# A change to a kernel

A Trainium2 kernel in Tile for eight cores. Each change is traced through the code before it is run; then its result is given, and at the end why.

## The inputs

From the reference program:

~~~python
D_MODEL = 1024
BATCH = 1
SEQ = 2048
DEPTH = 1
CHUNK = 64
LRU_WIDTH = 512
LRU_HEADS = 8
LRU_HEAD_DIM = LRU_WIDTH // LRU_HEADS
LRU_CONV_WIDTH = 4
LRU_C = 8.0
GMLP_WIDTH = 512
GMLP_GROUPS = 4
GMLP_GROUP_DIM = GMLP_WIDTH // GMLP_GROUPS
GMLP_BLOCK = 128
MIX_WIDTH = LRU_WIDTH + GMLP_WIDTH
IN_COLS = 2 * LRU_WIDTH + 2 * GMLP_WIDTH
D_FF = 3 * D_MODEL
FFN_CONV_WIDTH = 3
N_MOD = 6
EPS = 1e-6
kernel_name = "hybrid_rglru_gmlp_convffn_block"
_first_inputs = setup_float32
_narrow_inputs = setup_float32
~~~

The reference program's inputs, by name, type and shape, before any split over the cores:

~~~text
x: bfloat16 [1, 2048, 1024]
c: bfloat16 [1, 1024]
w_ada: bfloat16 [1, 1024, 6144]
b_ada: bfloat16 [1, 6144]
g_mix_pre: bfloat16 [1, 1024]
g_mix_post: bfloat16 [1, 1024]
w_in: bfloat16 [1, 1024, 2048]
conv_w: bfloat16 [1, 4, 512]
conv_b: bfloat16 [1, 512]
w_rgate: bfloat16 [1, 8, 64, 64]
b_rgate: bfloat16 [1, 8, 64]
w_igate: bfloat16 [1, 8, 64, 64]
b_igate: bfloat16 [1, 8, 64]
lru_a: bfloat16 [1, 512]
v_norm_g: bfloat16 [1, 512]
v_norm_b: bfloat16 [1, 512]
w_spatial: bfloat16 [1, 4, 128, 128]
b_spatial: bfloat16 [1, 4, 128]
g_lru_out: bfloat16 [1, 512]
g_gmlp_out: bfloat16 [1, 512]
w_out: bfloat16 [1, 1024, 1024]
g_ffn_pre: bfloat16 [1, 1024]
g_ffn_post: bfloat16 [1, 1024]
w_up: bfloat16 [1, 1024, 6144]
ffn_conv_w: bfloat16 [1, 3, 6144]
ffn_conv_b: bfloat16 [1, 6144]
w_down: bfloat16 [1, 3072, 1024]
~~~

## The kernel

This version passes the check below. Parts that the changes do not touch are left out, as marked.

~~~python
import contextlib
from concourse import bass, mybir
from concourse.libnrt import (
    TRN2_NUM_CORES_PER_NODE,
    PhysicalAddress,
    get_dma_mask_from_physical,
    logical_to_physical_core_id,
)
from concourse.masks import make_identity
AF = mybir.ActivationFunctionType
OP = mybir.AluOpType
F32 = mybir.dt.float32
BF = mybir.dt.bfloat16
AX = mybir.AxisListType
ET = mybir.EngineType
EPS = 1e-6
ALL8 = ("core_a", "core_b", "hbm")
EARLY = 8
def input_shard_spec():
    return {"c": (None, ALL8), "w_ada": (None, ALL8, None)}
def kernel(tc, ins, outs):
    nc = tc.nc
    ins = {k: v[:] for k, v in ins.items()}
    out = outs[0][:][0]
    x = ins["x"][0]
    groups = [list(range(8))]
    w_in, w_out, w_up, w_down = (ins[k][0] for k in ("w_in", "w_out", "w_up", "w_down"))
    w_ada = ins["w_ada"][0]
    sync_dep = mybir.DependencyInfo(mybir.DependencyClass.Sync, mybir.DependencyReason.DATA)
    with (
        tc.sbuf_pool(name="const", bufs=1) as cp,
        tc.sbuf_pool(name="ring", bufs=8) as wp,
        tc.sbuf_pool(name="work", bufs=2) as tp,
        tc.psum_pool(name="ps", bufs=8) as pp,
        contextlib.ExitStack() as stack,
        tc.manual_schedule(engines={ET.PE, ET.Activation, ET.DVE, ET.Pool, ET.SP}),
    ):
        mp = stack.enter_context(tc.sbuf_pool(name="mid", bufs=1))
        def ps(shape=(128, 512), dt=F32):
            return pp.tile(list(shape), dt, tag="ps", name="ps")
        def rows(ap):
            return ap.flatten().rearrange("(r p) -> r p", p=128)
        V, A, P, T = nc.vector, nc.scalar, nc.gpsimd, nc.tensor
        flight = []
        def stream(dst, src, after=None):
            d = nc.sync.dma_start(out=dst, in_=src)
            if len(flight) >= 3:
                tc.add_manual_dep(d.ins, flight[-3], sync_dep, reason="bounded queue")
            if after is not None:
                tc.add_manual_dep(d.ins, after, sync_dep, reason="after a send")
            flight.append(d.ins.name)
        def kmaj(w, c0, after=None, nm="wk"):
            t = wp.tile([128, 8, 512], BF, tag="w", name=nm)
            src = w[:, c0 : c0 + 512].rearrange("(k p) c -> p k c", p=128)
            stream(t[:, 0:4, :], src[:, 0:4, :])
            stream(t[:, 4:8, :], src[:, 4:8, :], after)
            return t
        def rmaj(w, r0, after=None, nm="wr"):
            t = wp.tile([128, 4, 1024], BF, tag="w", name=nm)
            src = w[r0 : r0 + 512, :].rearrange("(k p) c -> p k c", p=128)
            stream(t[:, 0:2, :], src[:, 0:2, :])
            stream(t[:, 2:4, :], src[:, 2:4, :], after)
            return t
        ones = cp.tile([128, 512], BF, name="ones")
        V.memset(ones[:], 1.0)
        la = cp.tile([128, 4], BF, name="la")
        A.dma_start(out=la[:], in_=ins["lru_a"][0].rearrange("(b p) -> p b", p=128))
        dum = cp.tile([128, 1], F32, name="dum")
        A.activation(dum[:], ones[:, 0:1], AF.Tanh)
        c_t = cp.tile([128, 1], BF, name="c_t")
        nc.sync.dma_start(out=c_t[:], in_=ins["c"].rearrange("a p -> p a"))
        ada01 = mp.tile([128, 2048], BF, tag="m4a", name="ada01")
        nc.sync.dma_start(out=ada01[:, 0:1024], in_=w_ada[:, 0:1024])
        xb = cp.tile([128, 2, 1024], BF, name="xb")
        xh = mp.tile([4, 1024], BF, name="xh")
        spid = nc.sync.partition_id()
        nc.sync.dma_start(out=xh[:], in_=x[bass.ds((spid * 256 + 2044) % 2048, 4), :])
        for t in (1, 0):
            nc.sync.dma_start(out=xb[:, t, :], in_=x[bass.ds(spid * 256 + t * 128, 128), :])
        nc.sync.dma_start(out=ada01[:, 1024:2048], in_=w_ada[:, 1024:2048])
        def rowset(names, eng, nm):
            n = sum(k for _, k in names)
            t = mp.tile([n, 128], BF, name=nm)
            off, pos = {}, 0
            for name, k in names:
                eng.dma_start(out=t[pos : pos + k, :], in_=rows(ins[name]))
                off[name] = pos
                pos += k
            return t, off
        pE, offE = rowset(
            [("b_ada", 48), ("g_mix_pre", 8), ("conv_w", 16), ("conv_b", 4), ("b_rgate", 4), ("b_igate", 4)], P, "pE"
        )
        parts, everys = [], []
        for i, n in enumerate((16, 8, 24)):
            parts.append(cp.tile([128, n], F32, name=f"part{i}"))
            everys.append(cp.tile([128, 8, n], F32, name=f"every{i}"))
        class Gather:
            def __init__(self, dst, name):
                self.dst = dst
                self.ctx = tc.collective(replica_groups=groups, shared_outs=[dst], sems=1, stream=name)
                self.cc = self.ctx.__enter__()
            def send(self, src):
                cc = self.cc
                (recv,) = cc.sems
                inc = cc.remote_dma_broadcast_einops(self.dst, src, remote_sem=recv, repeat="R p f -> S p R f")
                cc.wait_inc(recv, inc, acquire=[self.dst])
                self.ctx.__exit__(None, None, None)
        x_mod0 = Gather(everys[0][:], "mod0")
        ident = cp.tile([128, 128], BF, name="ident")
        make_identity(nc, ident[:])
        mhalf = cp.tile([128, 2], F32, name="mhalf")
        V.memset(mhalf[:], -0.5)
        mrow = cp.tile([128, 8], F32, name="mrow")
        V.memset(mrow[:], 1.0)
        V.memset(mrow[:, 0:1], 0.0)
        cA = cp.tile([128, 4, 9], F32, name="cA")
        cH = cp.tile([128, 4, 9], F32, name="cH")
        V.memset(cA[:], 0.0)
        V.memset(cH[:], 0.0)
        hall = cp.tile([128, 9, 16], BF, name="hall")
        V.memset(hall[:, 0, :], 0.0)
        wg = []
        for nm in ("w_rgate", "w_igate"):
            t = cp.tile([128, 4, 128], BF, name="bd_" + nm)
            V.memset(t[:], 0.0)
            wg.append(t)
        zeros = mp.tile([128, 256], F32, name="zeros")
        V.memset(zeros[:], 0.0)
        vpid = V.partition_id()
        mask = cp.tile([128, 1], F32, name="mask")
        V.tensor_copy(out=mask[:], in_=mrow[:, bass.ds(vpid, 1)])
        def tiny(nm, n=1, p=128, bufs=2):
            return tp.tile([p, n], F32, tag=nm, name=nm, bufs=bufs)
        def pw(dst, src):
            n = src.shape[-1]
            P.tensor_tensor(out=dst, in0=src, in1=mhalf[: src.shape[0], 0:n], op=OP.pow)
        def keep_busy(n):
            pw_ = ps()
            for _ in range(n):
                T.matmul(pw_[:], lhsT=ones[:, 0:128], rhs=ones[:], start=True, stop=True)
        keep_busy(10)
        cth = cp.tile([128, 1], F32, name="cth")
        A.activation(cth[:], c_t[:], AF.Tanh, scale=0.5)
        chalf = cp.tile([128, 1], F32, name="chalf")
        V.tensor_scalar(out=chalf[:], in0=c_t[:], scalar1=0.5, scalar2=None, op0=OP.mult)
        cact = cp.tile([128, 1], BF, name="cact")
        V.scalar_tensor_tensor(out=cact[:], in0=cth[:], scalar=1.0, in1=chalf[:], op0=OP.add, op1=OP.mult)
        def mod_mm(pm, src, b0, b1):
            for b in range(b0, b1):
                T.matmul(pm[:, b : b + 1], lhsT=src[:, b * 128 : (b + 1) * 128], rhs=cact[:], start=True, stop=True)
# ... lines 151 to 155 left out
        ab = cp.tile([128, 4], F32, name="ab")
        e = cp.tile([128, 4], F32, name="e")
        d = cp.tile([128, 4], F32, name="d")
        s = cp.tile([128, 4], F32, name="s")
        s2 = cp.tile([128, 4], F32, name="s2")
        acc = cp.tile([128, 4], F32, name="acc")
        relu = cp.tile([128, 4], F32, name="relu")
        sp = cp.tile([128, 4], F32, name="sp")
        sp2 = cp.tile([128, 4], F32, name="sp2")
        spm4 = cp.tile([128, 4], F32, name="spm4")
        def softplus():
# ... lines 167 to 181 left out
            )
            yield V.tensor_scalar(out=sp2[:], in0=sp[:], scalar1=2.0, scalar2=None, op0=OP.mult)
            yield V.tensor_scalar(out=spm4[:], in0=sp[:], scalar1=-4.0, scalar2=None, op0=OP.mult)
        soft = softplus()
        def step(n):
            for _ in range(n):
                next(soft, None)
        xn = mp.tile([128, 2, 1024], BF, tag="m4b", name="xn")
        scr = tp.tile([128, 1024], BF, tag="scq", name="scq")
        xhs = mp.tile([4, 1024], BF, name="xhs")
        sah, sch, rh = tiny("sah"), tiny("sch"), tiny("rh")
        A.activation(ab[:], la[:], AF.Abs)
        A.activation(e[:], ab[:], AF.Exp, scale=-1.0)
        step(8)
        A.activation(xhs[:], xh[:], AF.Square, accum_out=sah[0:4])
        V.tensor_scalar(out=sch[0:4], in0=sah[0:4], scalar1=1024 * EPS, scalar2=None, op0=OP.add)
        pw(rh[0:4], sch[0:4])
        rx = {}
        sums = {t: (tiny("sa"), tiny("sb"), tiny("sc"), tiny("r")) for t in (1, 0)}
        for t in (1, 0):
            sa, sb, sc, r = sums[t]
            A.activation(scr[:, 0:512], xb[:, t, 0:512], AF.Square, accum_out=sa[:])
            V.scalar_tensor_tensor(
                out=scr[:, 512:1024], in0=xb[:, t, 512:1024], scalar=1.0, in1=xb[:, t, 512:1024],
                op0=OP.mult, op1=OP.mult, accum_out=sb[:],
            )
            step(1)
            V.tensor_scalar(out=sc[:], in0=sb[:], scalar1=sa[:], scalar2=1024 * EPS, op0=OP.add, op1=OP.add)
            pw(r[:], sc[:])
            rx[t] = r
            if t == 1:
                V.tensor_scalar(
                    out=xhs[:], in0=xh[:], scalar1=rh[0:4], scalar2=32.0, op0=OP.mult, op1=OP.mult
                )
        p0_copy = A.copy(parts[0][:], pm0[:, 0:16]).ins.name
        x_mod0.send(parts[0][:])
        x_mod1 = Gather(everys[1][:], "mod1")
        V.tensor_scalar(out=xn[:, 1, :], in0=xb[:, 1, :], scalar1=rx[1][:], scalar2=32.0, op0=OP.mult, op1=OP.mult)
        V.tensor_scalar(out=xn[:, 0, :], in0=xb[:, 0, :], scalar1=rx[0][:], scalar2=32.0, op0=OP.mult, op1=OP.mult)
        cE = cp.tile([128, 84], F32, name="cE")
        ptE = ps((128, 84), BF)
        banks = [ps((128, 3, 260), BF) for _ in range(3)]
        def bank(k, lo, hi):
            return banks[k // 3][:, k % 3, lo:hi]
        def transp(t):
            for k in range(8):
                T.transpose(bank(k, 4 + t * 128, 132 + t * 128), xn[:, t, k * 128 : (k + 1) * 128], ident[:])
        for k in range(8):
            T.transpose(bank(k, 0, 4), xhs[:, k * 128 : (k + 1) * 128], ident[0:4, 0:4])
        transp(1)
        T.transpose(ptE[:], pE[:], ident[0:84, 0:84])
        sh1 = cp.tile([128, 16], F32, name="sh1")
        V.tensor_reduce(out=sh1[:], in_=everys[0][:].rearrange("p r f -> p f r"), axis=AX.X, op=OP.add)
        V.tensor_copy(out=cE[:], in_=ptE[:])
        def colE(name, i=0, n=1):
            return cE[:, offE[name] + i : offE[name] + i + n]
        keep_busy(1)
        transp(0)
        keep_busy(2)
        dconv = mp.tile([128, 4, 4, 128], BF, name="dconv")
        def diag(b, eng):
            for k in range(4):
                w = colE("conv_w", 4 * k + b)
                if eng is V:
                    V.tensor_scalar(out=dconv[:, b, k, :], in0=ident[:], scalar1=w, scalar2=None, op0=OP.mult)
                else:
                    A.activation(dconv[:, b, k, :], ident[:], AF.Copy, scale=w)
        S1 = cp.tile([128, 8], F32, name="S1")
        V.tensor_tensor(out=sh1[:], in0=sh1[:], in1=colE("b_ada", 0, 16), op=OP.add)
        V.scalar_tensor_tensor(
            out=S1[:], in0=sh1[:, 8:16], scalar=1.0, in1=colE("g_mix_pre", 0, 8), op0=OP.add, op1=OP.mult
        )
        hT = mp.tile([128, 8, 288], BF, name="hT")
        def modulate(eng, dst, src, k, S, sh):
            if eng is V:
                V.tensor_scalar(
                    out=dst, in0=src, scalar1=S[:, k : k + 1], scalar2=sh[:, k : k + 1], op0=OP.mult, op1=OP.add
                )
            else:
                A.activation(dst, src, AF.Identity, scale=S[:, k : k + 1], bias=sh[:, k : k + 1])
        KORD = (0, 3, 1, 2, 4, 5, 6, 7)
# ... lines 263 to 266 left out
        hb = cp.tile([128, 8], F32, name="hb")
        V.tensor_scalar(out=hb[:], in0=colE("b_rgate", 0, 8), scalar1=0.5, scalar2=None, op0=OP.mult)
# ... lines 269 to 271 left out
        win = {}
        t = wp.tile([128, 8, 512], BF, tag="w", name="win0")
# ... lines 274 to 277 left out
        win[0] = t
# ... lines 279 to 282 left out
        ada2 = mp.tile([128, 1024], BF, name="ada2")
        stream(ada2[:], w_ada[:, 2048:3072])
        win[3] = kmaj(w_in, 1536, None, "win3")
        win[2] = kmaj(w_in, 1024, None, "win2")
        win[1] = kmaj(w_in, 512, None, "win1")
        wout = {}
        wout[0] = rmaj(w_out, 0, None, "wout0")
        wsp = mp.tile([128, 4, 128], BF, name="wsp")
        P.dma_start(out=wsp[:], in_=ins["w_spatial"][0].rearrange("g i j -> i g j"))
        vnb = mp.tile([128, 512], BF, name="vnb")
        P.dma_start(out=vnb[:], in_=ins["v_norm_b"].broadcast_to([128, 512]))
        bsp = mp.tile([1, 512], BF, name="bsp")
        P.dma_start(out=bsp[:], in_=ins["b_spatial"].rearrange("a g i -> a (g i)"))
# ... lines 296 to 299 left out
        pb = mp.tile([96, 128], BF, name="pb")
        pc = mp.tile([96, 128], BF, name="pc")
        fcw = rows(ins["ffn_conv_w"])
        P.dma_start(out=pb[:], in_=fcw[0:96, :])
        P.dma_start(out=pc[0:48, :], in_=fcw[96:144, :])
        P.dma_start(out=pc[48:96, :], in_=rows(ins["ffn_conv_b"]))
        av = mp.tile([128, 4, 256], F32, name="av")
        qv = mp.tile([128, 4, 256], F32, name="qv")
        hl = mp.tile([128, 4, 256], F32, name="hl")
        Ac = mp.tile([128, 4, 256], F32, name="Ac")
        carry = cp.tile([128, 2, 4], F32, name="carry")
        pz, zbs, pxs, xcbs, pgs, tis = {}, {}, {}, {}, {}, {}
        def z_mm(b, lo=0, hi=8):
            if lo == 0:
                pz[b] = ps((128, 259))
            for k in KORD[lo:hi]:
                T.matmul(
                    pz[b][:], lhsT=win[0][:, k, b * 128 : (b + 1) * 128], rhs=hT[:, k, 29:288],
                    start=(k == 0), stop=(k == 7),
                )
        def z_out(b):
            zbs[b] = tp.tile([128, 259], BF, tag="zb", name="zb", bufs=3)
            V.tensor_copy(out=zbs[b][:], in_=pz[b][:])
            V.tensor_scalar(out=zbs[b][:, 0:3], in0=zbs[b][:, 0:3], scalar1=mask[:], scalar2=None, op0=OP.mult)
        def conv_mm(b):
            pxs[b] = ps((128, 256))
            for k in range(4):
                T.matmul(
                    pxs[b][:], lhsT=dconv[:, b, k, :], rhs=zbs[b][:, k : k + 256], start=(k == 0), stop=(k == 3)
                )
        def conv_out(b):
            xcbs[b] = tp.tile([128, 256], BF, tag="xcb", name="xcb", bufs=4)
            V.tensor_scalar(out=xcbs[b][:], in0=pxs[b][:], scalar1=colE("conv_b", b), scalar2=None, op0=OP.add)
        def gates_mm(b):
            pgs[b] = ps((128, 2, 256))
            for i in range(2):
                T.matmul(pgs[b][:, i, :], lhsT=wg[i][:, b, :], rhs=xcbs[b][:], start=True, stop=True)
        def gate_act(b):
            tr = pgs[b][:, 0, :]
            A.activation(hl[:, b, :], pgs[b][:, 1, :], AF.Tanh, scale=0.5, bias=hb[:, 4 + b : 5 + b])
            A.activation(tr, tr, AF.Tanh, scale=0.5, bias=hb[:, b : b + 1])
            A.activation(av[:, b, :], tr, AF.Exp, scale=spm4[:, b : b + 1], bias=spm4[:, b : b + 1])
            A.activation(qv[:, b, :], tr, AF.Tanh, scale=sp2[:, b : b + 1], bias=sp2[:, b : b + 1])
        def gate_in(b):
            V.scalar_tensor_tensor(
                out=hl[:, b, :], in0=hl[:, b, :], scalar=1.0, in1=xcbs[b][:], op0=OP.add, op1=OP.mult
            )
        def gate_vec(b):
            V.scalar_tensor_tensor(
                out=hl[:, b, :], in0=av[:, b, :], scalar=1.0, in1=hl[:, b, :], op0=OP.add, op1=OP.mult
            )
        def decay_scan(b):
            V.tensor_tensor_scan(
                out=Ac[:, b, :], data0=av[:, b, :], data1=zeros[:], initial=1.0, op0=OP.mult, op1=OP.add
            )
        uT = mp.tile([128, 2, 4, 128], BF, name="uT")
        gT = mp.tile([128, 2, 4, 128], BF, name="gT")
        vn = mp.tile([128, 2, 512], BF, name="vn")
        pv, pu, pg = {}, {}, {}
        def v_mm(t, k0=0, k1=8):
            if k0 == 0:
                pv[t] = ps()
            for k in range(k0, k1):
                T.matmul(
                    pv[t][:], lhsT=hT[:, k, 32 + t * 128 : 160 + t * 128], rhs=win[3][:, k, :],
                    start=(k == 0), stop=(k == 7),
                )
        def c_mm(dst, t, w):
            dst[t] = ps((128, 4, 128))
            for b in range(4):
                for k in range(8):
                    T.matmul(
                        dst[t][:, b, :], lhsT=w[:, k, b * 128 : (b + 1) * 128],
                        rhs=hT[:, k, 32 + t * 128 : 160 + t * 128], start=(k == 0), stop=(k == 7),
                    )
        def colL(name, i=0, n=1):
            return cL[:, offL[name] + i : offL[name] + i + n]
        wsT = mp.tile([128, 4, 128], BF, name="wsT")
        Tb = mp.tile([128, 4, 128], F32, name="Tb")
        cL = cp.tile([128, 36], F32, name="cL")
        fcol = cp.tile([128, 192], F32, name="fcol")
        call = cp.tile([128, 8, 8], F32, name="call")
        z_mm(0)
        z_mm(1)
        z_out(0)
        z_mm(2, 0, 4)
        conv_mm(0)
        z_out(1)
        conv_out(0)
        z_mm(2, 4, 8)
        gates_mm(0)
        conv_mm(1)
        gate_act(0)
        diag(3, V)
        conv_out(1)
        z_mm(3, 0, 4)
        gates_mm(1)
        z_out(2)
# ... lines 398 to 420 left out
        V.tensor_copy(out=parts[1][:], in_=pm1[:, 0:8])
# ... lines 422 to 428 left out
        V.tensor_copy(out=wsT[:], in_=ptW[:])
# ... lines 430 to 433 left out
        V.tensor_copy(out=cL[:], in_=ptL[:])
# ... lines 435 to 437 left out
        for b in range(0, 4, 2):
            A.activation(qv[:, b : b + 2, :], qv[:, b : b + 2, :], AF.Sqrt, scale=0.25)
        A.copy(fcol[:], pt[:])
        V.tensor_copy(out=carry[:, 0, :], in_=Ac[:, :, 255])
        pT = ps((128, 4, 128))
        for g in range(4):
            T.matmul(pT[:, g, :], lhsT=vnb[:, g * 128 : (g + 1) * 128], rhs=wsT[:, g, :], start=True, stop=False)
            T.matmul(pT[:, g, :], lhsT=ones[0:1, 0:128], rhs=bsp[:, g * 128 : (g + 1) * 128], start=False, stop=True)
        c_mm(pu, 1, win[2])
        v_mm(0)
        def bx(b):
            V.tensor_tensor(out=hl[:, b, :], in0=hl[:, b, :], in1=qv[:, b, :], op=OP.mult)
        def state_scan(b):
            V.tensor_tensor_scan(
                out=hl[:, b, :], data0=av[:, b, :], data1=hl[:, b, :], initial=0.0, op0=OP.mult, op1=OP.add
            )
        bx(0)
        bx(1)
        state_scan(0)
        bx(2)
        state_scan(1)
        bx(3)
        state_scan(2)
        state_scan(3)
        h_copy = V.tensor_copy(out=carry[:, 1, :], in_=hl[:, :, 255]).ins.name
        c_mm(pg, 1, win[1])
        c_mm(pu, 0, win[2])
        c_mm(pg, 0, win[1])
        gcs = {}
        def mod_cols(i, b0, n, name):
            m = cp.tile([128, n], F32, name=name)
            V.tensor_reduce(out=m[:], in_=everys[i][:].rearrange("p r f -> p f r"), axis=AX.X, op=OP.add)
            V.tensor_tensor(out=m[:], in0=m[:], in1=colE("b_ada", b0, n), op=OP.add)
            return m
        def gate_cols(nm, m):
            gcs[nm] = cp.tile([128, 8], BF, name="gc" + nm)
            V.scalar_tensor_tensor(
                out=gcs[nm][:], in0=m, scalar=32.0, in1=colL(nm, 0, 8), op0=OP.mult, op1=OP.mult
            )
        def gate_rows(nm, G):
            for half in range(2):
                pG = ps()
                for k in range(4):
                    kk = half * 4 + k
                    T.matmul(
                        pG[:, k * 128 : (k + 1) * 128], lhsT=gcs[nm][:, kk : kk + 1].broadcast_to([128, 128]),
                        rhs=ident[:], start=True, stop=True,
                    )
                A.copy(G[:, half * 512 : (half + 1) * 512], pG[:])
        gv, mv, rvs = {}, {}, {}
        def v_stats(t):
            gv[t] = tp.tile([128, 512], F32, tag="gv", name="gv")
            A.activation(gv[t][:], pv[t][:], AF.Gelu_apprx_tanh)
            st = tp.tile([128, 6], F32, tag="st", name="st")
            V.bn_stats(out=st[:], in_=gv[t][:])
            mv[t] = tp.tile([128, 2], F32, tag="mv", name="mv")
            V.bn_aggr(out=mv[t][:], in_=st[:])
            ve = tiny("ve")
            V.tensor_scalar(out=ve[:], in0=mv[t][:, 1:2], scalar1=EPS, scalar2=None, op0=OP.add)
            rvs[t] = tiny("rv")
            pw(rvs[t][:], ve[:])
        def v_norm(t):
            V.tensor_scalar(
                out=vn[:, t, :], in0=gv[t][:], scalar1=mv[t][:, 0:1], scalar2=rvs[t][:], op0=OP.subtract, op1=OP.mult
            )
        yb = mp.tile([128, 8, 2, 128], BF, tag="m4b", name="yb")
        ysq = mp.tile([128, 8, 2, 128], BF, tag="m4a", name="ysq")
        hin = cp.tile([128, 4], F32, name="hin")
        sms = {}
        def gmlp_mm(t):
            sms[t] = ps((128, 4, 128))
            for g in range(4):
                T.matmul(
                    sms[t][:, g, :], lhsT=vn[:, t, g * 128 : (g + 1) * 128], rhs=wsT[:, g, :], start=True, stop=True
                )
        def gmlp(t):
            sm = tp.tile([128, 4, 128], BF, tag="h", name="sm")
            for g in range(4):
                V.scalar_tensor_tensor(
                    out=sm[:, g, :], in0=sms[t][:, g, :], scalar=colL("v_norm_g", g), in1=Tb[:, g, :],
                    op0=OP.mult, op1=OP.add,
                )
            V.tensor_tensor(out=yb[:, 4:8, t, :], in0=sm[:], in1=uT[:, t], op=OP.mult)
            A.activation(ysq[:, 4:8, t, :], yb[:, 4:8, t, :], AF.Square)
        def lru_out(t):
            h = tp.tile([128, 4, 128], BF, tag="h", name="h")
            for b in range(4):
                V.scalar_tensor_tensor(
                    out=h[:, b, :], in0=Ac[:, b, t * 128 : t * 128 + 128], scalar=hin[:, b : b + 1],
                    in1=hl[:, b, t * 128 : t * 128 + 128], op0=OP.mult, op1=OP.add,
                )
            V.tensor_tensor(out=yb[:, 0:4, t, :], in0=h[:], in1=gT[:, t], op=OP.mult)
            A.activation(ysq[:, 0:4, t, :], yb[:, 0:4, t, :], AF.Square)
        x_carry.send(carry[:].rearrange("p a b -> p (a b)"))
        x_mod2 = Gather(everys[2][:], "mod2")
        wout[1] = rmaj(w_out, 512, h_copy, "wout1")
        ada35 = wp.tile([128, 3072], BF, tag="w", name="ada35")
        stream(ada35[:], w_ada[:, 3072:6144])
        wup = {}
        for j in range(6):
            for q in range(2):
                wup[j, q] = kmaj(w_up, q * 3072 + j * 512, None, "wup")
        wdn = [rmaj(w_down, j * 512, None, "wdn") for j in range(6)]
        def row_scale(eng, part, b):
            g = colL(("g_lru_out", "g_gmlp_out")[part], b)
            if eng is V:
                V.tensor_scalar(out=wout[part][:, b, :], in0=wout[part][:, b, :], scalar1=g, scalar2=None, op0=OP.mult)
            else:
                A.activation(wout[part][:, b, :], wout[part][:, b, :], AF.Copy, scale=g)
        v_stats(1)
        A.activation(gT[:, 1], pg[1][:], AF.Gelu_apprx_tanh)
        A.activation(uT[:, 1], pu[1][:], AF.Gelu_apprx_tanh)
        row_scale(A, 0, 0)
        row_scale(A, 0, 1)
        A.copy(Tb[:], pT[:])
        v_norm(1)
        cS = cp.tile([128, 4, 9], F32, name="cS")
        V.tensor_copy(out=cA[:, :, 1:9], in_=call[:, :, 0:4].rearrange("p r b -> p b r"))
        V.tensor_copy(out=cH[:, :, 1:9], in_=call[:, :, 4:8].rearrange("p r b -> p b r"))
        def fl(t):
            return t[:].rearrange("p b r -> p (b r)")
        V.tensor_tensor_scan(out=fl(cS), data0=fl(cA), data1=fl(cH), initial=0.0, op0=OP.mult, op1=OP.add)
        V.tensor_copy(out=hin[:].unsqueeze(2), in_=cS[:, :, bass.ds(vpid, 1)])
        gmlp_mm(1)
        row_scale(A, 0, 2)
        lru_out(1)
        row_scale(V, 0, 3)
        gmlp(1)
        v_stats(0)
        A.activation(uT[:, 0], pu[0][:], AF.Gelu_apprx_tanh)
        A.activation(gT[:, 0], pg[0][:], AF.Gelu_apprx_tanh)
        for b in range(4):
            row_scale(V, 1, b)
        md1 = mod_cols(1, 16, 8, "md1")
        gate_cols("g_mix_post", md1[:])
        x2 = cp.tile([128, 2, 1024], F32, name="x2")
        xn2 = cp.tile([128, 2, 1024], BF, name="xn2")
        h2T = cp.tile([128, 8, 288], BF, name="h2T")
        wo = {}
        def wo_mm(t, part):
            if t not in wo:
                wo[t] = (ps((128, 2)), {})
            pss, banks_ = wo[t]
            for half in range(2):
                p_ = ps()
                for b in range(4):
                    T.matmul(
                        p_[:], lhsT=yb[:, part * 4 + b, t, :],
                        rhs=wout[part][:, b, half * 512 : half * 512 + 512], start=(b == 0), stop=(b == 3),
                    )
                banks_[part, half] = p_
                if half == 0:
                    for b in range(4):
                        T.matmul(
                            pss[:, part : part + 1], lhsT=ysq[:, part * 4 + b, t, :], rhs=ones[:, 0:1],
                            start=(b == 0), stop=(b == 3),
                        )
        H = (slice(0, 512), slice(512, 1024))
        def wo_norm(t, G, p0, p1):
            pss, banks_ = wo[t]
            yo = tp.tile([128, 1024], BF, tag="yob", name="yo")
            yq = tp.tile([128, 1024], BF, tag="yq", name="yq")
            ss = tiny("ss", 2)
            rys = {}
            def ry_of(part):
                ssy, rys[part] = tiny(f"ssy{part}"), tiny(f"ry{part}")
                V.tensor_scalar(
                    out=ssy[:], in0=pss[:, part : part + 1], scalar1=1.0 / 512, scalar2=EPS, op0=OP.mult, op1=OP.add
                )
                pw(rys[part][:], ssy[:])
            ry_of(p0)
            for half in range(2):
                A.activation(yo[:, H[half]], banks_[p0, half][:], AF.Copy, scale=rys[p0][:])
            yield
            ry_of(p1)
            yield
            for half in range(2):
                V.scalar_tensor_tensor(
                    out=yo[:, H[half]], in0=banks_[p1, half][:], scalar=rys[p1][:], in1=yo[:, H[half]],
                    op0=OP.mult, op1=OP.add,
                )
            yield
            for half in range(2):
                sc_ = tp.tile([128, 512], BF, tag="sc_", name="sc_")
                A.activation(sc_[:], yo[:, H[half]], AF.Square, accum_out=ss[:, half : half + 1])
            yield
            for half in range(2):
                V.tensor_tensor(out=yq[:, H[half]], in0=yo[:, H[half]], in1=G[:, H[half]], op=OP.mult)
            s1, ro = tiny("s1"), tiny("ro")
            V.tensor_scalar(
                out=s1[:], in0=ss[:, 0:1], scalar1=ss[:, 1:2], scalar2=1024 * EPS, op0=OP.add, op1=OP.add
            )
            pw(ro[:], s1[:])
            yield
            ss3 = tiny("ss3", 2)
            scq = tp.tile([128, 1024], BF, tag="scq", name="scq")
            for half in range(2):
                V.scalar_tensor_tensor(
                    out=x2[:, t, H[half]], in0=yq[:, H[half]], scalar=ro[:], in1=xb[:, t, H[half]],
                    op0=OP.mult, op1=OP.add,
                )
            yield
            for half in range(2):
                A.activation(scq[:, H[half]], x2[:, t, H[half]], AF.Square, accum_out=ss3[:, half : half + 1])
            yield
            s3, r2, r32 = tiny("s3"), tiny("r2"), tiny("r32")
            V.tensor_scalar(
                out=s3[:], in0=ss3[:, 0:1], scalar1=ss3[:, 1:2], scalar2=1024 * EPS, op0=OP.add, op1=OP.add
            )
            pw(r2[:], s3[:])
            yield
            V.tensor_scalar(out=r32[:], in0=r2[:], scalar1=32.0, scalar2=None, op0=OP.mult)
            V.tensor_scalar(
                out=xn2[:, t, 0:512], in0=x2[:, t, 0:512], scalar1=r2[:], scalar2=32.0, op0=OP.mult, op1=OP.mult
            )
            A.activation(xn2[:, t, 512:1024], x2[:, t, 512:1024], AF.Copy, scale=r32[:])
            yield
        def h2(t):
            for half in range(2):
                bank_ = ps((128, 4, 128), BF)
                for k in range(4):
                    kk = half * 4 + k
                    T.transpose(bank_[:, k, :], xn2[:, t, kk * 128 : (kk + 1) * 128], ident[:])
                for k in range(4):
                    kk = half * 4 + k
                    modulate((V, A)[half], h2T[:, kk, 32 + t * 128 : 160 + t * 128], bank_[:, k, :], kk, S2, sh2)
        wo_mm(1, 0)
        n1 = wo_norm(1, G1_ := cp.tile([128, 1024], BF, name="G1"), 0, 1)
        next(n1)
        gate_rows("g_mix_post", G1_)
        lru_out(0)
        wo_mm(1, 1)
        next(n1)
        v_norm(0)
        next(n1)
        next(n1)
        gmlp_mm(0)
        next(n1)
        pm2 = ps((128, 24))
        mod_mm(pm2, ada35, 0, 24)
        V.tensor_copy(out=parts[2][:], in_=pm2[:, 0:24])
        x_mod2.send(parts[2][:])
        x_halo = Gather(hall[:, 1:9, :], "halo")
        next(n1)
        next(n1)
        gmlp(0)
        wo_mm(0, 0)
        n0 = wo_norm(0, G1_, 0, 1)
        wo_mm(0, 1)
        md = mod_cols(2, 24, 24, "md")
        S2 = cp.tile([128, 8], F32, name="S2")
        V.scalar_tensor_tensor(
            out=S2[:], in0=md[:, 8:16], scalar=1.0, in1=colL("g_ffn_pre", 0, 8), op0=OP.add, op1=OP.mult
        )
        sh2 = md[:, 0:8]
        next(n1)
        next(n1)
        h2(1)
        hs_ = cp.tile([128, 8, 2], BF, name="hs_")
        V.tensor_copy(out=hs_[:], in_=h2T[:, :, 286:288])
        x_halo.send(hs_[:].rearrange("p a b -> p (a b)"))
        gate_cols("g_ffn_post", md[:, 16:24])
        act = cp.tile([128, 24, 256], BF, name="act")
        ub = cp.tile([128, EARLY, 2, 258], BF, name="ub")
        def up_mm(f, q, c0, n):
            pf = ps((128, n))
            for k in (0, 4, 1, 5, 2, 6, 3, 7):
                T.matmul(
                    pf[:], lhsT=wup[f // 4, q][:, k, (f % 4) * 128 : (f % 4 + 1) * 128],
                    rhs=h2T[:, k, 30 + c0 : 30 + c0 + n], start=(k == 0), stop=(k == 7),
                )
            return pf
        def up_keep(f, c0, n):
            for q in range(2):
                pf = up_mm(f, q, c0, n)
                A.copy(ub[:, f, q, c0 : c0 + n], pf[:])
        def taps(f, srcs):
            halves = []
            for q in range(2):
                fb = q * 24 + f
                u = srcs[q]
                cv = tp.tile([128, 256], F32, tag=f"cv{q}", name="cv")
                A.activation(
                    cv[:], u[:, 2:258], AF.Identity, scale=fcol[:, 96 + fb : 97 + fb],
                    bias=fcol[:, 144 + fb : 145 + fb],
                )
                V.scalar_tensor_tensor(
                    out=cv[:], in0=u[:, 1:257], scalar=fcol[:, 48 + fb : 49 + fb], in1=cv[:], op0=OP.mult, op1=OP.add
                )
                co = tp.tile([128, 256], BF, tag=f"co{q}", name="co")
                V.scalar_tensor_tensor(
                    out=co[:], in0=u[:, 0:256], scalar=fcol[:, fb : fb + 1], in1=cv[:], op0=OP.mult, op1=OP.add
                )
                halves.append(co)
            def finish():
                ge = tp.tile([128, 256], BF, tag="ge", name="ge")
                A.activation(ge[:], halves[0][:], AF.Gelu_apprx_tanh)
                P.tensor_tensor(out=act[:, f, :], in0=ge[:], in1=halves[1][:], op=OP.mult)
            return finish
        for f in range(EARLY):
            up_keep(f, 130, 128)
            next(n0, None)
        for _ in n0:
            pass
        h2(0)
        V.tensor_copy(
            out=h2T[:, :, 30:32],
            in_=hall[:, bass.ds(vpid, 1), :].rearrange("p r (k c) -> p (r k) c", k=8),
        )
        for f in range(EARLY):
            up_keep(f, 0, 130)
        stack.close()
        lp = stack.enter_context(tc.sbuf_pool(name="late", bufs=1, reuse_waits="tile"))
        gats = [
            [lp.tile([128, n_, 1024], BF, name=f"gat{t}_{k}") for k, n_ in enumerate((1,) * 7)]
            for t in range(2)
        ]
        fo = lp.tile([128, 2, 1024], BF, name="fo")
        G2 = lp.tile([128, 1024], BF, name="G2")
        yof = [lp.tile([128, 1024], F32, name=f"yof{t}") for t in range(2)]
        gate_rows("g_ffn_post", G2)
        pend = None
        kept = list(range(EARLY))
        for i, f in enumerate(range(EARLY, 24)):
            todo = [taps(f, [up_mm(f, q, 0, 258) for q in range(2)])]
            if kept and i % 2 == 0:
                g = kept.pop(0)
                todo.append(taps(g, [ub[:, g, q, :] for q in range(2)]))
            for p_ in pend or ():
                p_()
            pend = todo
        for p_ in pend:
            p_()
        assert not kept
        chunks = [(0, 512), (512, 256), (768, 256)]
        FORD = list(range(EARLY, 24)) + list(range(EARLY))
        def down(t):
            pd = []
            for c0, n in chunks:
                p_ = ps((128, n))
                for f in FORD:
                    T.matmul(
                        p_[:], lhsT=act[:, f, t * 128 : t * 128 + 128], rhs=wdn[f // 4][:, f % 4, c0 : c0 + n],
                        start=(f == FORD[0]), stop=(f == FORD[-1]),
                    )
                pd.append(p_)
            return pd
        def final(t, pd):
            yo = yof[t]
            ss = tiny("ssf", 3)
            for i, (c0, n) in enumerate(chunks):
                sc_ = tp.tile([128, 512], BF, tag="sc_", name="sc_")
# ... lines 790 to 804 left out
        def open_gather(t):
            ctx = tc.collective(
                replica_groups=groups, shared_outs=[g_[:] for g_ in gats[t]], sems=7, stream=f"gather{t}"
            )
            return ctx, ctx.__enter__()
        def gather(t, ctx, cc):
            ov = out.rearrange("(r t p) d -> t p r d", r=8, p=128)[t]
            for arm in tc.SwitchCoreId([ET.Pool, ET.SP], n=512):
                rank = arm.logical % 8
                if rank == 0:
                    nc.sync.dma_start(out=ov[:, 0, :], in_=fo[:, t, :])
                    cc.wait_entry_barrier(synchronizes=[g_[:] for g_ in gats[t]])
                    for i in (0, 1, 3, 4, 5, 2, 6):
                        cc.wait_inc(cc.sems[i], 8, acquire=[gats[t][i][:]])
# ... lines 819 to 839 left out
~~~

## The check

Each version is built for the chip and then run in the instruction-level simulator with its race detector on. The run must end, and the outputs must be finite and agree with the reference within bounds. A version can fail by a data race, a semaphore race, a deadlock, NaN or inf, wrong values, a read of memory that it has not written, or a refusal by the build. The simulator fills memory that was never written with NaN and refuses most reads of bytes that still belong to an earlier tile. Tile gives a tile its slot at its first write; tiles of one tag take their slots in the order in which the code first writes them, while other ready work may be reordered; a deadlock over slots is found when the kernel is built. The race detector takes semaphore waits and drains, with what follows from them, as order. Queue order serves between TensorE's matmuls and transposes, except in the row-tile case below; on another engine it does not order a compute instruction's write after an earlier compute instruction's read, whatever the distance. It also counts as data races, when nothing orders them, two engines on one PSUM bank and 32-partition quadrant, reads included; two matmuls from different row tiles of one tiling mode into one bank and quadrant; and two Pool instructions in which different Q7 cores both read or both write the same 16 partitions, the cores being counted from each operand's start partition. A wait on an engine's compute instruction covers its earlier compute instructions. Most reads of SBUF or PSUM bytes last written under another tensor's name are refused, padding included.

## Change 1, to the kernel above

~~~diff
--- before.py
+++ after.py
@@ -15,7 +15,7 @@
 ET = mybir.EngineType
 EPS = 1e-6
 ALL8 = ("core_a", "core_b", "hbm")
-EARLY = 8
+EARLY = 6
 def input_shard_spec():
     return {"c": (None, ALL8), "w_ada": (None, ALL8, None)}
 def kernel(tc, ins, outs):
@@ -63,21 +63,21 @@
             return t
         ones = cp.tile([128, 512], BF, name="ones")
         V.memset(ones[:], 1.0)
-        la = cp.tile([128, 4], BF, name="la")
-        A.dma_start(out=la[:], in_=ins["lru_a"][0].rearrange("(b p) -> p b", p=128))
-        dum = cp.tile([128, 1], F32, name="dum")
-        A.activation(dum[:], ones[:, 0:1], AF.Tanh)
+        xb = cp.tile([128, 2, 1024], BF, name="xb")
+        xh = mp.tile([4, 1024], BF, name="xh")
+        apid = A.partition_id()
+        for t in (1, 0):
+            A.dma_start(out=xb[:, t, :], in_=x[bass.ds(apid * 256 + t * 128, 128), :])
+        A.dma_start(out=xh[:], in_=x[bass.ds((apid * 256 + 2044) % 2048, 4), :])
         c_t = cp.tile([128, 1], BF, name="c_t")
         nc.sync.dma_start(out=c_t[:], in_=ins["c"].rearrange("a p -> p a"))
         ada01 = mp.tile([128, 2048], BF, tag="m4a", name="ada01")
         nc.sync.dma_start(out=ada01[:, 0:1024], in_=w_ada[:, 0:1024])
-        xb = cp.tile([128, 2, 1024], BF, name="xb")
-        xh = mp.tile([4, 1024], BF, name="xh")
-        spid = nc.sync.partition_id()
-        nc.sync.dma_start(out=xh[:], in_=x[bass.ds((spid * 256 + 2044) % 2048, 4), :])
-        for t in (1, 0):
-            nc.sync.dma_start(out=xb[:, t, :], in_=x[bass.ds(spid * 256 + t * 128, 128), :])
+        la = cp.tile([128, 4], BF, name="la")
+        nc.sync.dma_start(out=la[:], in_=ins["lru_a"][0].rearrange("(b p) -> p b", p=128))
         nc.sync.dma_start(out=ada01[:, 1024:2048], in_=w_ada[:, 1024:2048])
+        dum = cp.tile([128, 1], F32, name="dum")
+        A.activation(dum[:], ones[:, 0:1], AF.Tanh)
         def rowset(names, eng, nm):
             n = sum(k for _, k in names)
             t = mp.tile([n, 128], BF, name=nm)
@@ -193,12 +193,9 @@
         A.activation(ab[:], la[:], AF.Abs)
         A.activation(e[:], ab[:], AF.Exp, scale=-1.0)
         step(8)
-        A.activation(xhs[:], xh[:], AF.Square, accum_out=sah[0:4])
-        V.tensor_scalar(out=sch[0:4], in0=sah[0:4], scalar1=1024 * EPS, scalar2=None, op0=OP.add)
-        pw(rh[0:4], sch[0:4])
+        sums = {t: (tiny("sa"), tiny("sb"), tiny("sc"), tiny("r")) for t in (1, 0)}
         rx = {}
-        sums = {t: (tiny("sa"), tiny("sb"), tiny("sc"), tiny("r")) for t in (1, 0)}
-        for t in (1, 0):
+        def stats(t):
             sa, sb, sc, r = sums[t]
             A.activation(scr[:, 0:512], xb[:, t, 0:512], AF.Square, accum_out=sa[:])
             V.scalar_tensor_tensor(
@@ -209,15 +206,17 @@
             V.tensor_scalar(out=sc[:], in0=sb[:], scalar1=sa[:], scalar2=1024 * EPS, op0=OP.add, op1=OP.add)
             pw(r[:], sc[:])
             rx[t] = r
-            if t == 1:
-                V.tensor_scalar(
-                    out=xhs[:], in0=xh[:], scalar1=rh[0:4], scalar2=32.0, op0=OP.mult, op1=OP.mult
-                )
+        stats(1)
+        stats(0)
+        A.activation(xhs[:], xh[:], AF.Square, accum_out=sah[0:4])
+        V.tensor_scalar(out=xn[:, 1, :], in0=xb[:, 1, :], scalar1=rx[1][:], scalar2=32.0, op0=OP.mult, op1=OP.mult)
         p0_copy = A.copy(parts[0][:], pm0[:, 0:16]).ins.name
+        V.tensor_scalar(out=xn[:, 0, :], in0=xb[:, 0, :], scalar1=rx[0][:], scalar2=32.0, op0=OP.mult, op1=OP.mult)
+        V.tensor_scalar(out=sch[0:4], in0=sah[0:4], scalar1=1024 * EPS, scalar2=None, op0=OP.add)
+        pw(rh[0:4], sch[0:4])
+        V.tensor_scalar(out=xhs[:], in0=xh[:], scalar1=rh[0:4], scalar2=32.0, op0=OP.mult, op1=OP.mult)
         x_mod0.send(parts[0][:])
         x_mod1 = Gather(everys[1][:], "mod1")
-        V.tensor_scalar(out=xn[:, 1, :], in0=xb[:, 1, :], scalar1=rx[1][:], scalar2=32.0, op0=OP.mult, op1=OP.mult)
-        V.tensor_scalar(out=xn[:, 0, :], in0=xb[:, 0, :], scalar1=rx[0][:], scalar2=32.0, op0=OP.mult, op1=OP.mult)
         cE = cp.tile([128, 84], F32, name="cE")
         ptE = ps((128, 84), BF)
         banks = [ps((128, 3, 260), BF) for _ in range(3)]
@@ -226,17 +225,16 @@
         def transp(t):
             for k in range(8):
                 T.transpose(bank(k, 4 + t * 128, 132 + t * 128), xn[:, t, k * 128 : (k + 1) * 128], ident[:])
+        T.transpose(ptE[:], pE[:], ident[0:84, 0:84])
+        A.copy(cE[:], ptE[:])
+        transp(1)
+        sh1 = cp.tile([128, 16], F32, name="sh1")
+        V.tensor_reduce(out=sh1[:], in_=everys[0][:].rearrange("p r f -> p f r"), axis=AX.X, op=OP.add)
+        def colE(name, i=0, n=1):
+            return cE[:, offE[name] + i : offE[name] + i + n]
+        transp(0)
         for k in range(8):
             T.transpose(bank(k, 0, 4), xhs[:, k * 128 : (k + 1) * 128], ident[0:4, 0:4])
-        transp(1)
-        T.transpose(ptE[:], pE[:], ident[0:84, 0:84])
-        sh1 = cp.tile([128, 16], F32, name="sh1")
-        V.tensor_reduce(out=sh1[:], in_=everys[0][:].rearrange("p r f -> p f r"), axis=AX.X, op=OP.add)
-        V.tensor_copy(out=cE[:], in_=ptE[:])
-        def colE(name, i=0, n=1):
-            return cE[:, offE[name] + i : offE[name] + i + n]
-        keep_busy(1)
-        transp(0)
         keep_busy(2)
         dconv = mp.tile([128, 4, 4, 128], BF, name="dconv")
         def diag(b, eng):
@@ -319,8 +317,8 @@
                 )
         def z_out(b):
             zbs[b] = tp.tile([128, 259], BF, tag="zb", name="zb", bufs=3)
-            V.tensor_copy(out=zbs[b][:], in_=pz[b][:])
-            V.tensor_scalar(out=zbs[b][:, 0:3], in0=zbs[b][:, 0:3], scalar1=mask[:], scalar2=None, op0=OP.mult)
+            V.tensor_copy(out=zbs[b][:, 3:259], in_=pz[b][:, 3:259])
+            V.tensor_scalar(out=zbs[b][:, 0:3], in0=pz[b][:, 0:3], scalar1=mask[:], scalar2=None, op0=OP.mult)
         def conv_mm(b):
             pxs[b] = ps((128, 256))
             for k in range(4):
@@ -336,14 +334,19 @@
                 T.matmul(pgs[b][:, i, :], lhsT=wg[i][:, b, :], rhs=xcbs[b][:], start=True, stop=True)
         def gate_act(b):
             tr = pgs[b][:, 0, :]
+            A.activation(tr, tr, AF.Tanh, scale=0.5, bias=hb[:, b : b + 1])
             A.activation(hl[:, b, :], pgs[b][:, 1, :], AF.Tanh, scale=0.5, bias=hb[:, 4 + b : 5 + b])
-            A.activation(tr, tr, AF.Tanh, scale=0.5, bias=hb[:, b : b + 1])
             A.activation(av[:, b, :], tr, AF.Exp, scale=spm4[:, b : b + 1], bias=spm4[:, b : b + 1])
             A.activation(qv[:, b, :], tr, AF.Tanh, scale=sp2[:, b : b + 1], bias=sp2[:, b : b + 1])
         def gate_in(b):
-            V.scalar_tensor_tensor(
-                out=hl[:, b, :], in0=hl[:, b, :], scalar=1.0, in1=xcbs[b][:], op0=OP.add, op1=OP.mult
-            )
+            if b < 3:
+                g_ = tp.tile([128, 256], F32, tag="cvp", name="g_")
+                P.tensor_tensor(out=g_[:], in0=hl[:, b, :], in1=xcbs[b][:], op=OP.mult)
+                P.tensor_tensor(out=hl[:, b, :], in0=g_[:], in1=xcbs[b][:], op=OP.add)
+            else:
+                V.scalar_tensor_tensor(
+                    out=hl[:, b, :], in0=hl[:, b, :], scalar=1.0, in1=xcbs[b][:], op0=OP.add, op1=OP.mult
+                )
         def gate_vec(b):
             V.scalar_tensor_tensor(
                 out=hl[:, b, :], in0=av[:, b, :], scalar=1.0, in1=hl[:, b, :], op0=OP.add, op1=OP.mult
@@ -379,8 +382,10 @@
         cL = cp.tile([128, 36], F32, name="cL")
         fcol = cp.tile([128, 192], F32, name="fcol")
         call = cp.tile([128, 8, 8], F32, name="call")
-        z_mm(0)
-        z_mm(1)
+        z_mm(0, 0, 4)
+        z_mm(1, 0, 4)
+        z_mm(0, 4, 8)
+        z_mm(1, 4, 8)
         z_out(0)
         z_mm(2, 0, 4)
         conv_mm(0)
@@ -444,25 +449,24 @@
             T.matmul(pT[:, g, :], lhsT=vnb[:, g * 128 : (g + 1) * 128], rhs=wsT[:, g, :], start=True, stop=False)
             T.matmul(pT[:, g, :], lhsT=ones[0:1, 0:128], rhs=bsp[:, g * 128 : (g + 1) * 128], start=False, stop=True)
         c_mm(pu, 1, win[2])
-        v_mm(0)
         def bx(b):
-            V.tensor_tensor(out=hl[:, b, :], in0=hl[:, b, :], in1=qv[:, b, :], op=OP.mult)
+            (P if b > 1 else V).tensor_tensor(out=hl[:, b, :], in0=hl[:, b, :], in1=qv[:, b, :], op=OP.mult)
         def state_scan(b):
             V.tensor_tensor_scan(
                 out=hl[:, b, :], data0=av[:, b, :], data1=hl[:, b, :], initial=0.0, op0=OP.mult, op1=OP.add
             )
         bx(0)
+        state_scan(0)
         bx(1)
-        state_scan(0)
+        state_scan(1)
         bx(2)
-        state_scan(1)
+        state_scan(2)
         bx(3)
-        state_scan(2)
         state_scan(3)
         h_copy = V.tensor_copy(out=carry[:, 1, :], in_=hl[:, :, 255]).ins.name
         c_mm(pg, 1, win[1])
+        v_mm(0)
         c_mm(pu, 0, win[2])
-        c_mm(pg, 0, win[1])
         gcs = {}
         def mod_cols(i, b0, n, name):
             m = cp.tile([128, n], F32, name=name)
@@ -517,8 +521,10 @@
                     out=sm[:, g, :], in0=sms[t][:, g, :], scalar=colL("v_norm_g", g), in1=Tb[:, g, :],
                     op0=OP.mult, op1=OP.add,
                 )
+            yield
             V.tensor_tensor(out=yb[:, 4:8, t, :], in0=sm[:], in1=uT[:, t], op=OP.mult)
             A.activation(ysq[:, 4:8, t, :], yb[:, 4:8, t, :], AF.Square)
+            yield
         def lru_out(t):
             h = tp.tile([128, 4, 128], BF, tag="h", name="h")
             for b in range(4):
@@ -526,11 +532,16 @@
                     out=h[:, b, :], in0=Ac[:, b, t * 128 : t * 128 + 128], scalar=hin[:, b : b + 1],
                     in1=hl[:, b, t * 128 : t * 128 + 128], op0=OP.mult, op1=OP.add,
                 )
+            yield
             V.tensor_tensor(out=yb[:, 0:4, t, :], in0=h[:], in1=gT[:, t], op=OP.mult)
             A.activation(ysq[:, 0:4, t, :], yb[:, 0:4, t, :], AF.Square)
+            yield
         x_carry.send(carry[:].rearrange("p a b -> p (a b)"))
         x_mod2 = Gather(everys[2][:], "mod2")
-        wout[1] = rmaj(w_out, 512, h_copy, "wout1")
+        wout[1] = wp.tile([128, 4, 1024], BF, tag="w", name="wout1")
+        src1 = w_out[512:1024, :].rearrange("(k p) c -> p k c", p=128)
+        stream(wout[1][:, 0:2, :], src1[:, 0:2, :], h_copy)
+        stream(wout[1][:, 2:4, :], src1[:, 2:4, :])
         ada35 = wp.tile([128, 3072], BF, tag="w", name="ada35")
         stream(ada35[:], w_ada[:, 3072:6144])
         wup = {}
@@ -545,12 +556,14 @@
             else:
                 A.activation(wout[part][:, b, :], wout[part][:, b, :], AF.Copy, scale=g)
         v_stats(1)
+        row_scale(A, 0, 0)
         A.activation(gT[:, 1], pg[1][:], AF.Gelu_apprx_tanh)
         A.activation(uT[:, 1], pu[1][:], AF.Gelu_apprx_tanh)
-        row_scale(A, 0, 0)
+        A.copy(Tb[:], pT[:])
         row_scale(A, 0, 1)
-        A.copy(Tb[:], pT[:])
-        v_norm(1)
+        row_scale(A, 0, 2)
+        md1 = mod_cols(1, 16, 8, "md1")
+        gate_cols("g_mix_post", md1[:])
         cS = cp.tile([128, 4, 9], F32, name="cS")
         V.tensor_copy(out=cA[:, :, 1:9], in_=call[:, :, 0:4].rearrange("p r b -> p b r"))
         V.tensor_copy(out=cH[:, :, 1:9], in_=call[:, :, 4:8].rearrange("p r b -> p b r"))
@@ -558,18 +571,17 @@
             return t[:].rearrange("p b r -> p (b r)")
         V.tensor_tensor_scan(out=fl(cS), data0=fl(cA), data1=fl(cH), initial=0.0, op0=OP.mult, op1=OP.add)
         V.tensor_copy(out=hin[:].unsqueeze(2), in_=cS[:, :, bass.ds(vpid, 1)])
+        G1 = cp.tile([128, 1024], BF, name="G1")
+        gate_rows("g_mix_post", G1)
+        list(lru_out(1))
+        v_norm(1)
         gmlp_mm(1)
-        row_scale(A, 0, 2)
-        lru_out(1)
         row_scale(V, 0, 3)
-        gmlp(1)
+        list(gmlp(1))
         v_stats(0)
         A.activation(uT[:, 0], pu[0][:], AF.Gelu_apprx_tanh)
-        A.activation(gT[:, 0], pg[0][:], AF.Gelu_apprx_tanh)
         for b in range(4):
             row_scale(V, 1, b)
-        md1 = mod_cols(1, 16, 8, "md1")
-        gate_cols("g_mix_post", md1[:])
         x2 = cp.tile([128, 2, 1024], F32, name="x2")
         xn2 = cp.tile([128, 2, 1024], BF, name="xn2")
         h2T = cp.tile([128, 8, 288], BF, name="h2T")
@@ -662,27 +674,32 @@
                     kk = half * 4 + k
                     modulate((V, A)[half], h2T[:, kk, 32 + t * 128 : 160 + t * 128], bank_[:, k, :], kk, S2, sh2)
         wo_mm(1, 0)
-        n1 = wo_norm(1, G1_ := cp.tile([128, 1024], BF, name="G1"), 0, 1)
+        n1 = wo_norm(1, G1, 0, 1)
         next(n1)
-        gate_rows("g_mix_post", G1_)
-        lru_out(0)
+        c_mm(pg, 0, win[1])
         wo_mm(1, 1)
+        lru0 = lru_out(0)
+        A.activation(gT[:, 0], pg[0][:], AF.Gelu_apprx_tanh)
+        next(lru0)
         next(n1)
         v_norm(0)
         next(n1)
         next(n1)
+        next(lru0, None)
         gmlp_mm(0)
         next(n1)
+        gmlp0 = gmlp(0)
+        wo_mm(0, 0)
+        next(n1)
+        next(gmlp0)
+        next(n1)
+        next(gmlp0, None)
         pm2 = ps((128, 24))
         mod_mm(pm2, ada35, 0, 24)
         V.tensor_copy(out=parts[2][:], in_=pm2[:, 0:24])
         x_mod2.send(parts[2][:])
         x_halo = Gather(hall[:, 1:9, :], "halo")
-        next(n1)
-        next(n1)
-        gmlp(0)
-        wo_mm(0, 0)
-        n0 = wo_norm(0, G1_, 0, 1)
+        n0 = wo_norm(0, G1, 0, 1)
         wo_mm(0, 1)
         md = mod_cols(2, 24, 24, "md")
         S2 = cp.tile([128, 8], F32, name="S2")
@@ -711,26 +728,33 @@
             for q in range(2):
                 pf = up_mm(f, q, c0, n)
                 A.copy(ub[:, f, q, c0 : c0 + n], pf[:])
-        def taps(f, srcs):
+        def taps(f, srcs, own=None):
             halves = []
             for q in range(2):
                 fb = q * 24 + f
                 u = srcs[q]
-                cv = tp.tile([128, 256], F32, tag=f"cv{q}", name="cv")
+                cv = own[q] if own else tp.tile([128, 256], F32, tag=f"cv{q}", name="cv")
                 A.activation(
                     cv[:], u[:, 2:258], AF.Identity, scale=fcol[:, 96 + fb : 97 + fb],
                     bias=fcol[:, 144 + fb : 145 + fb],
                 )
-                V.scalar_tensor_tensor(
-                    out=cv[:], in0=u[:, 1:257], scalar=fcol[:, 48 + fb : 49 + fb], in1=cv[:], op0=OP.mult, op1=OP.add
-                )
-                co = tp.tile([128, 256], BF, tag=f"co{q}", name="co")
-                V.scalar_tensor_tensor(
-                    out=co[:], in0=u[:, 0:256], scalar=fcol[:, fb : fb + 1], in1=cv[:], op0=OP.mult, op1=OP.add
-                )
+                co = own[2 + q] if own else tp.tile([128, 256], BF, tag=f"co{q}", name="co")
+                def tap(eng, dst, j):
+                    w = fcol[:, j * 48 + fb : j * 48 + fb + 1]
+                    if eng is V:
+                        V.scalar_tensor_tensor(
+                            out=dst[:], in0=u[:, j : j + 256], scalar=w, in1=cv[:], op0=OP.mult, op1=OP.add
+                        )
+                    else:
+                        pr = own[5 + j]
+                        P.tensor_tensor(out=pr[:], in0=u[:, j : j + 256], in1=w.broadcast_to([128, 256]), op=OP.mult)
+                        P.tensor_tensor(out=dst[:], in0=pr[:], in1=cv[:], op=OP.add)
+                eng = P if own and q else V
+                tap(eng, cv, 1)
+                tap(eng, co, 0)
                 halves.append(co)
             def finish():
-                ge = tp.tile([128, 256], BF, tag="ge", name="ge")
+                ge = own[4] if own else tp.tile([128, 256], BF, tag="ge", name="ge")
                 A.activation(ge[:], halves[0][:], AF.Gelu_apprx_tanh)
                 P.tensor_tensor(out=act[:, f, :], in0=ge[:], in1=halves[1][:], op=OP.mult)
             return finish
@@ -756,13 +780,14 @@
         G2 = lp.tile([128, 1024], BF, name="G2")
         yof = [lp.tile([128, 1024], F32, name=f"yof{t}") for t in range(2)]
         gate_rows("g_ffn_post", G2)
+        own_ = [lp.tile([128, 256], d_, name=f"own{i}") for i, d_ in enumerate((F32, F32, BF, BF, BF, F32, F32))]
         pend = None
         kept = list(range(EARLY))
         for i, f in enumerate(range(EARLY, 24)):
             todo = [taps(f, [up_mm(f, q, 0, 258) for q in range(2)])]
-            if kept and i % 2 == 0:
+            if kept and i % 3 == 1:
                 g = kept.pop(0)
-                todo.append(taps(g, [ub[:, g, q, :] for q in range(2)]))
+                todo.append(taps(g, [ub[:, g, q, :] for q in range(2)], own_))
             for p_ in pend or ():
                 p_()
             pend = todo
~~~

### Trace

1. Hunks in order.
 - `EARLY` goes from 8 to 6; this touches `ub`, the `up_keep` loops, `kept` and `FORD`.
 - `xb` and `xh` loads move to the ACT queue with `apid`; `la` moves to SP; `dum` comes later.
 - The statistics become `stats(t)`; `xn`, `p0_copy` and the `xhs` scaling are reordered.
 - `ptE` is transposed first and `cE` is copied by ACT; `xhs` transposes come last; one `keep_busy` is gone.
 - `z_out` writes two disjoint ranges.
 - `gate_act` swaps two Tanh calls; `gate_in` uses Pool for b<3 with tag `cvp`.
 - `z_mm(0)` and `z_mm(1)` are interleaved.
 - `bx` uses Pool for b>1; `v_mm(0)` and `c_mm(pg, 0, ...)` move later.
 - `gmlp` and `lru_out` become generators.
 - `wout[1]`'s first half waits on `h_copy`.
 - `md1`, `gate_cols`, `G1` and `gate_rows` move up.
 - The `n1` section is reordered.
 - `taps` gets `own`, with seven new tiles in the late pool, and kept work runs at `i % 3 == 1`.

2. Loads. `apid = A.partition_id()` feeds `x[bass.ds(apid * 256 + t * 128, 128), :]`. Core 7 with t=1 reads rows 1920 to 2047. The halo reads 2044 on core 0 and 1788 on core 7, four rows each, in bounds. ACT issues HWDGE copies just as SP does. No printed line still uses `spid`.

3. Statistics. Are the values written before use? `stats(1)` and `stats(0)` fill `rx` before both `xn` writes. `xhs` is first square scratch, then `sch`, `rh` and the final scaling follow in order. `p0_copy` is still bound to a name. `sums` is defined before `stats` runs. Closed by `rx[t] = r`.

4. Transposes. `ptE` needs `pE` and `ident`, both written earlier. `A.copy(cE[:], ptE[:])` is a PSUM read by ScalarE, which is allowed. Each of `banks` holds 3·260·2 = 1560 bytes, below 2048. The four-column `xhs` output starts at 520-byte multiples and has even length, so the two-slot transpose writes land in place. Does writing it after `transp(0)` damage anything? A transpose overwrites its own addresses and clears only written bits; nothing accumulates there. All of it precedes `hT`; the modulate calls that read the banks are among the left-out lines.

5. z path. `zbs[b][:, 3:259]` plus `zbs[b][:, 0:3]` covers all 259 columns, both read from `pz`. `KORD[0:4]` is 0,3,1,2 and begins with k=0, so `start` comes first; `KORD[4:8]` ends with 7, so `stop` is last. `pz[0]` and `pz[1]` are separate banks, so the open groups do not clear each other's bits.

6. Pool gate. Old value: (hl+1)·xcb. New: `g_` = hl·xcb, then hl = g_+xcb, the same. All operands are SBUF; `xcbs` is a bf16 SBUF tile, so Pool touches no PSUM. Could the third `g_` overwrite the first, with two buffers? The add for b=1 reads what the multiply for b=1 wrote, so it waits on that multiply, which covers the add for b=0; the multiply for b=2 follows. Ordered.

7. `bx` on Pool for b=2 and 3 is an in-place product of `hl` and `qv`, both fp32 SBUF, read next by `state_scan` on VectorE. Those are tracked cross-engine dependencies, and the starts are partition 0, so each Q7 core keeps its own 16 partitions.

8. PSUM ring, eight slots. Before `gate_rows`: pT, pv1, pu1, pg1, pv0, pu0, six at most. The reads of pv1, pg1, pu1 and pT precede `gate_rows`, which takes two; no cycle. Then `gmlp_mm(1)` takes one with pv0 and pu0, freed by `gmlp(1)`, `v_stats(0)` and the uT activation. `wo_mm(1, 0)` takes three; the first `next(n1)` frees two; pg0 makes two; `wo_mm(1, 1)` makes four; the gT activation frees pg0. The second and third `next(n1)` free pss and both banks. sms0 is one, `wo_mm(0, 0)` makes four, `next(gmlp0)` leaves three, pm2 is four until its copy, and `wo_mm(0, 1)` brings five. `h2(1)` adds two and gives them back; `up_keep` adds two. The peak is eight or less, with releases earlier in program order.

9. Weight ring, eight slots. First writes: win0, win3, win2, win1, wout0, wout1, ada35 (seven), then wup. Can the later `c_mm(pg, 0, win[1])` hold up something it needs? It needs only win1 and `hT`; `wout1` and `ada35` have initial slots. SP may stall on wup until win1 frees, and PE reaches that without any wup. `h_copy` precedes both wout1 streams and does not depend on them. With `EARLY = 6`, wup j=0 and 1 serve both early passes, then j=1 serves f=6,7. `FORD` starts at 6 and returns to 0..5; six `wdn` tiles fit eight slots.

10. Generators. `lru_out` yields after `h` and again at the end; `next(lru0)` then `next(lru0, None)` therefore runs the `yb` and `ysq` writes before `wo_mm(0, 0)`. `gmlp0` is likewise finished before `wo_mm(0, 1)`. `list(...)` runs the t=1 versions fully before `wo_mm(1, 0)` and `wo_mm(1, 1)`. `gT[:, 0]` is written before the second `lru0` stage. Tag `h` is written in the order h1, sm1, h0, sm0, with h0 finished before sm0.

11. `wo_norm` has nine yields. `n1` is advanced once, once, twice, once, once, once, then twice after `S2`: nine, so `xn2` is complete before `h2(1)`. `n0` advances six times, then `for _ in n0` drains it before `h2(0)`.

12. `mod_cols(1, ...)` reads `everys[1]`; its send is among the left-out lines near `parts[1]`, and both the old and the new position come after `x_mod2` is opened. `colL` needs `cL`, which is copied earlier. `row_scale` still covers part 0 rows 0, 1, 2 and 3, and all of part 1.

13. Kept loop: i = 0..17. i % 3 == 1 gives 1, 4, 7, 10, 13, 16: six pops for six kept. The assertion holds. Early passes fill columns 130..257 then 0..129 of `ub`; taps read up to 258.

14. `own`: cv is own[0..1] (fp32), co own[2..3] (bf16), ge own[4], pr own[5] for j=0 and own[6] for j=1. On Pool: pr = u·w, dst = pr+cv, equal to the VectorE form. `u` is `ub`, never PSUM. `tap` is called inside its own q trip, so its closure values are right.

15. Is a single set of `own` tiles safe? Trip i=1 is finished at i=2; reuse starts at i=4. On Pool the j=0 add reads cv from the j=1 add, so it waits on it, covering own[6]'s read. The finishing product reads own[3] and waits on the j=0 add, covering own[5]. ACT's rewrite of own[1] waits across engines for the Pool readers.

16. Space. `cvp` adds 2·1024 = 2048 bytes; `ub` falls from 8256 to 6192. Late: 28672+4096+2048+8192 = 43008, plus 4·1024+3·512 = 5632 gives 48640. The printed mid tiles sum to about 53500, so late fits the same span and the peak does not grow. `reuse_waits="tile"` orders first writes there.

17. Weighing. No fault was found. The riskiest new access is Pool's repeated writing of `own[5 + j]`, closed by `P.tensor_tensor(out=dst[:], in0=pr[:], in1=cv[:], op=OP.add)` and by the later product on `halves[1]`. Left-out lines of the gate calls and gathers remain a small residue. The forecast is a pass.

Verdict before the run: it passes the check (chance of passing: 86 in 100).

### Result

The version passed the check.

## Why change 1 passed

A near version deadlocked:

~~~text
concourse.bass_interp.DeadlockException: Deadlock detected!
Tile co_1435 (needed by I-1441, InstTensorTensor from kernel.py::751) is waiting for a slot of tag 'co1' of pool 'work' (bufs=2); all of that tag's slots are held by co_1397, co_1425.
Tile ge_1476 (needed by I-1477, InstActivation from kernel.py::758) is waiting for a slot of tag 'ge' (without tag= or offset=, a tile's tag is its name) of pool 'work' (bufs=2); all of that tag's slots are held by ge_1442, ge_1473.
[cut]
~~~

From that version to this one:

~~~diff
--- before.py
+++ after.py
@@ -729,15 +729,15 @@
                 pf = up_mm(f, q, c0, n)
                 A.copy(ub[:, f, q, c0 : c0 + n], pf[:])
-        def taps(f, srcs, second=V):
+        def taps(f, srcs, own=None):
             halves = []
             for q in range(2):
                 fb = q * 24 + f
                 u = srcs[q]
-                cv = tp.tile([128, 256], F32, tag=f"cv{q}", name="cv")
+                cv = own[q] if own else tp.tile([128, 256], F32, tag=f"cv{q}", name="cv")
                 A.activation(
                     cv[:], u[:, 2:258], AF.Identity, scale=fcol[:, 96 + fb : 97 + fb],
                     bias=fcol[:, 144 + fb : 145 + fb],
                 )
-                co = tp.tile([128, 256], BF, tag=f"co{q}", name="co")
+                co = own[2 + q] if own else tp.tile([128, 256], BF, tag=f"co{q}", name="co")
                 def tap(eng, dst, j):
                     w = fcol[:, j * 48 + fb : j * 48 + fb + 1]
@@ -747,13 +747,13 @@
                         )
                     else:
-                        pr = tp.tile([128, 256], F32, tag="cvp", name="pr")
+                        pr = own[5 + j]
                         P.tensor_tensor(out=pr[:], in0=u[:, j : j + 256], in1=w.broadcast_to([128, 256]), op=OP.mult)
                         P.tensor_tensor(out=dst[:], in0=pr[:], in1=cv[:], op=OP.add)
-                eng = (V, second)[q]
+                eng = P if own and q else V
                 tap(eng, cv, 1)
                 tap(eng, co, 0)
                 halves.append(co)
             def finish():
-                ge = tp.tile([128, 256], BF, tag="ge", name="ge")
+                ge = own[4] if own else tp.tile([128, 256], BF, tag="ge", name="ge")
                 A.activation(ge[:], halves[0][:], AF.Gelu_apprx_tanh)
                 P.tensor_tensor(out=act[:, f, :], in0=ge[:], in1=halves[1][:], op=OP.mult)
@@ -781,4 +781,5 @@
         yof = [lp.tile([128, 1024], F32, name=f"yof{t}") for t in range(2)]
         gate_rows("g_ffn_post", G2)
+        own_ = [lp.tile([128, 256], d_, name=f"own{i}") for i, d_ in enumerate((F32, F32, BF, BF, BF, F32, F32))]
         pend = None
         kept = list(range(EARLY))
@@ -787,5 +788,5 @@
             if kept and i % 3 == 1:
                 g = kept.pop(0)
-                todo.append(taps(g, [ub[:, g, q, :] for q in range(2)], P))
+                todo.append(taps(g, [ub[:, g, q, :] for q in range(2)], own_))
             for p_ in pend or ():
                 p_()
~~~

The easiest break was a queue-and-slot cycle on Pool. Trip i=1 traces the new `taps(f, ...)`, then the kept one, and only then `for p_ in pend or (): p_()`, so three `co1` tiles are live against `bufs=2`. In the near version `co_1397` fits trip 0, `co_1425` the new work of trip 1, and `co_1435` the kept tile. I-1441, an InstTensorTensor, writes it on Pool, since `second` was `P`. Its slot comes free only after the `P.tensor_tensor(out=act[:, f, :], ...)` of trip 0's `finish`, which stands behind I-1441 on the same Pool queue. That product also has to release `ge_1442`, so `ge_1476` waits too. The mapping of ids to trips is likely; the message names the tiles and tag.

The rule comes from the message and code: where `tc.manual_schedule` fixes an engine's order, as here, a write waiting for a slot must not precede, on that engine's queue, the read that releases it.

Here `co = own[2 + q] if own else ...` and `ge = own[4] if own else ...` take the kept work off those tags. The remaining `co1` writes are VectorE's, at most two unfinished. Before change 1 three were also live, but VectorE wrote `co`, so its wait left Pool free to finish.

On a chip. No chip run of this version is shown, and a pass in the simulator leaves that open.

The trace in hindsight. Steps 14 and 15 decided it as far as the trace went: they settle the arithmetic and the reuse of the `own` tiles, with trip 1 finished at trip 2 and reuse at trip 4. The real risk, the `co1` and `ge` slots against the Pool queue, was never examined; steps 8 and 9 counted only PSUM and the weight ring. Recounted and right: nine yields, six pops, 48640 bytes late, about 53500 mid. Steps 4, 8 and 12 rested partly on left-out lines (the modulate calls, the PSUM tiles of the gate stretch, the `mod1` send); the pass settles those doubts for the simulator only.

To carry over. When work that writes a rotating tile moves to another engine under `tc.manual_schedule`, count the live tiles of its tag at that write, and check that the read releasing the oldest slot is not queued later on the same engine.
